# A change to a kernel

A Trainium2 kernel in raw Bass. Each change is traced through the code before it is run; then its result is given, and at the end why.

## The inputs

From the reference program:

~~~python
D_MODEL = 1024
BATCH = 1
SEQ = 1024
DEPTH = 1
DEC_BATCH = 8
DEC_SEQ = 1
PAST_LEN = 8192
PAGE_SIZE = 128
NSA_HEADS = 8
NSA_KV_HEADS = 2
NSA_HPG = NSA_HEADS // NSA_KV_HEADS
HEAD_DIM = 64
NSA_WIDTH = NSA_HEADS * HEAD_DIM
CMP_BLOCK = 32
CMP_STRIDE = 16
CMP_HID = 256
SEL_BLOCK = 64
SEL_TOPN = 16
WINDOW = 512
Q_BLOCK = 64
MLSTM_HEADS = 4
MLSTM_DK = 128
MLSTM_DV = 128
MLSTM_WIDTH = MLSTM_HEADS * MLSTM_DV
MLSTM_CHUNK = 64
FFN_HIDDEN = ((8 * D_MODEL + 3 * 256 - 1) // (3 * 256)) * 256
REL_BUCKETS = 32
REL_MAX_DIST = 1024
N_KV_GROUPS = 6
OFF_QA = 0
OFF_KVA = OFF_QA + NSA_WIDTH
OFF_GA = OFF_KVA + N_KV_GROUPS * NSA_KV_HEADS * HEAD_DIM
OFF_QB = OFF_GA + 3 * NSA_HEADS
OFF_KB = OFF_QB + MLSTM_HEADS * MLSTM_DK
OFF_VB = OFF_KB + MLSTM_HEADS * MLSTM_DK
OFF_IFB = OFF_VB + MLSTM_WIDTH
OFF_OB = OFF_IFB + 2 * MLSTM_HEADS
OFF_MG = OFF_OB + MLSTM_WIDTH
N_IN = OFF_MG + 2 * D_MODEL
NEG = -1e30
BIG = 1e9
EPS = 1e-6
~~~

The reference program's inputs, by name, type and shape:

~~~text
x_prompt: float32 [1, 1024, 1024]
x_sample: float32 [8, 1, 1024]
c_prompt: float32 [1, 1024]
c_sample: float32 [8, 1024]
cache_nsa_kv: float32 [1, 640, 128, 4, 2, 64]
cache_nsa_win: float32 [1, 8, 512, 2, 2, 64]
state_mlstm_C: float32 [1, 8, 4, 128, 128]
state_mlstm_n: float32 [1, 8, 4, 128]
state_mlstm_m: float32 [1, 8, 4]
page_table: int32 [8, 64]
rel_bias: float32 [32, 8]
w_ada: float32 [1, 1024, 6144]
b_ada: float32 [1, 6144]
norm_mix_g: float32 [1, 1024]
norm_ffn_g: float32 [1, 1024]
w_in: float32 [1, 1024, 5408]
mlstm_gate_b: float32 [1, 8]
cmp_pe: float32 [1, 2, 32, 64]
cmp_w1: float32 [1, 2, 32, 64, 256]
cmp_w2: float32 [1, 2, 256, 64]
mlstm_norm_g: float32 [1, 512]
w_branch_a: float32 [1, 512, 1024]
w_branch_b: float32 [1, 512, 1024]
w_out: float32 [1, 1024, 1024]
w_ffn_in: float32 [1, 1024, 5632]
w_ffn_out: float32 [1, 2816, 1024]
w_ada_final: float32 [1024, 2048]
b_ada_final: float32 [2048]
norm_final_g: float32 [1024]
~~~

## The kernel

This version passes the check below. Parts that the changes do not touch are left out, as marked.

~~~python
from contextlib import ExitStack
import numpy as np
import concourse.bass as bass
from concourse import mybir
F32 = mybir.dt.float32
F32R = mybir.dt.float32r
I32 = mybir.dt.int32
U32 = mybir.dt.uint32
ALU = mybir.AluOpType
ACT = mybir.ActivationFunctionType
AX = mybir.AxisListType
P = 128
D = 1024
T = 1024
# ... lines 15 to 17 left out
NTI = T // P
GT = TT // 3
NG = 3
H = 8
G = 2
HD = 64
# ... lines 24 to 27 left out
STRIDE = 16
NPIECE = PAST // STRIDE
NCMP = NPIECE - 1
NCP = T // STRIDE - 1
# ... lines 32 to 36 left out
MD = 128
# ... lines 38 to 47 left out
NEG = -1e30
FLOOR = -1e20
# ... lines 50 to 52 left out
NFWD = 1152
# ... lines 54 to 56 left out
class Chain:
    def __init__(self, eng, sem, base=0):
        self.eng, self.sem, self.base, self.n, self.per = eng, sem, base, 0, None
    def start(self, i, per):
        self.i, self.per, self.n = i, per, 0
    def step(self, ins):
        ins.then_inc(self.sem, 1)
        self.n += 1
    def link(self, ins):
        self.step(ins)
        if self.per is None:
            self.eng.wait_ge(self.sem, self.base + self.n)
        else:
            self.eng.wait_ge(self.sem, self.i * self.per + self.base + self.n)
    def done(self):
        assert self.per == self.n, (self.per, self.n)
class Core:
    def __init__(self, nc, ins, outs):
        self.nc, self.i, self.o = nc, ins, outs
        self.ctx = ExitStack()
        self.stage_sems = []
    def sem(self, name, start=0):
        s = self.nc.alloc_semaphore(name=name)
        if start:
            self.nc.gpsimd.sem_inc(s, start)
        self.stage_sems.append(s)
        return s
    def lasting_sem(self, name):
        return self.nc.alloc_semaphore(name=name)
# ... lines 86 to 89 left out
    def sb(self, name, shape, dt=F32, ctx=None):
        return (ctx or self.ctx).enter_context(self.nc.sbuf_tensor(name, shape, dt))
    def ps(self, name, shape):
        return self.ctx.enter_context(self.nc.psum_tensor(name, shape, F32))
    def dram(self, name, shape, dt=F32):
        return self.nc.dram_tensor(name, shape, dt).ap()
def shared_buffers(k):
    k.bank = [k.ps(f"bank{n}", [P, 512]) for n in range(8)]
    k.ident = k.sb("ident", [P, P])
# ... lines 99 to 106 left out
    k.sel = k.sb("csel", [P, 9])
    k.biasfwd_d = k.dram("biasfwd_d", (H, NFWD))
# ... lines 109 to 111 left out
    for kv in range(2):
# ... lines 113 to 116 left out
def cache_compress(k):
    nc = k.nc
    NI, NJ = 2 * B, 8
    NK = NI * NJ
    HP = NPIECE // 2
# ... lines 122 to 142 left out
        cT, sel = k.cT, k.sel
# ... lines 144 to 157 left out
        block = ctx.enter_context(nc.Block())
# ... lines 159 to 182 left out
        def _(sp):
            nc.disable_value_cache = True
            sp.dma_start(pt[:, :], k.i["page_table"].rearrange("b n -> (b n)").rearrange("(o n) -> o n", o=1)).then_inc(s_pt, 16)
            sp.wait_ge(s_pt, 16)
            for t in range(NI):
                load_pages(sp, ET.SP, t, s_psp)
            nc.disable_value_cache = False
            sp.wait_ge(s_kst, 16 * NI)
# ... lines 191 to 508 left out
        block = ctx.enter_context(nc.Block())
        @block.sync
        def _(sp):
            for ti in range(NTI):
                if ti >= 3:
                    sp.wait_ge(s_xt, 2 * (ti - 2))
                sp.dma_start(xrow[:, ti % 3], k.i["x_prompt"][0, P * ti:P * ti + P, :]).then_inc(s_x[ti % 3], 16)
                if ti == 0:
                    sp.dma_start(xsrow, k.i["x_sample"].rearrange("b o d -> (b o) d")).then_inc(s_xs, 16)
# ... lines 518 to 533 left out
        def _(dve):
            for f in range(2 * NTI):
                ti, half = f // 2, f % 2
                dve.wait_ge(s_xt, f + 1)
                dve.tensor_copy(xT[:, 4 * half:4 * half + 4, P * ti:P * ti + P],
                                k.bank[f % 4][:, :].rearrange("p (q t) -> p q t", q=4)).then_inc(s_xc, 1)
            dve.wait_ge(s_xt, 2 * NTI + 1)
            dve.tensor_copy(xT[:, :, T:TT], k.bank[4][:, 0:B * DK].rearrange("p (c t) -> p c t", c=DK)).then_inc(s_xc, 1)
def norm(k, tag, src, n, dst, keep=None, load=None, rest=None):
# ... lines 543 to 552 left out
        block = ctx.enter_context(nc.Block())
        if keep is not None:
            @block.sync
            def _(sp):
                sp.dma_start(keep, src[:, :, :]).then_inc(s_keep, 16)
                for g in range(NG):
                    t = slice(GT * g, GT * g + GT)
                    sp.wait_ge(s_rest, DK * (g + 1))
                    sp.dma_start(k.uH_d[:, :, t], dst[:, :, t].bitcast(F32)).then_inc(k.s_ust, 16)
                    sp.dma_start(k.uL_d[:, :, t], rest[:, :, t].bitcast(F32)).then_inc(k.s_ust, 16)
                sp.wait_ge(s_keep, 16)
        if load is not None:
            @block.sync
            def _(sp):
                for g in range(NG):
                    sp.dma_start(src[:, :, GT * g:GT * g + GT], load[:, :, GT * g:GT * g + GT]).then_inc(s_load[g], 16)
# ... lines 569 to 583 left out
            def scale(g):
                w = GT if g < NG - 1 else T - GT * (NG - 1)
                for c in range(DK):
                    f = g * DK + c
                    act.wait_ge(s_mul, f + 1)
                    act.activation(dst[:, c, GT * g:GT * g + w], tmp[:, f % 4, 0:w], ACT.Identity, scale=k.modA[:, n, c, 0:1],
                                   bias=k.modT[:, shift + c, 0:1]).then_inc(s_out, 1)
# ... lines 591 to 615 left out
        def _(pe):
            for g in range(NG):
                for c in range(DK):
                    pe.wait_ge(s_sqd if c % 2 else s_sq, (g * DK + c) // 2 + 1)
                    pe.matmul(k.bank[g][:, 0:GT], k.ones[:, :], sq[:, (g * DK + c) % 4, :],
                              start=(c == 0), stop=(c == DK - 1)).then_inc(s_sum, 1)
# ... lines 622 to 678 left out
    NU = 13
    s_w, s_gb = [k.sem(f"s_mw{j}") for j in range(2)], k.sem("s_gb")
    s_wh, s_wl = k.sem("s_mwh"), k.sem("s_mwl")
    s_fill, s_ev, s_tr, s_trs, s_one = (k.sem(f"s_m{x}") for x in ("fill", "ev", "tr", "trs", "one"))
    s_sm, s_gbb, s_gbs, s_add = (k.sem(f"s_m{x}") for x in ("smst", "gbb", "gbs", "add"))
# ... lines 684 to 692 left out
        block = ctx.enter_context(nc.Block())
# ... lines 694 to 701 left out
            def load(u):
                if u < 12:
                    off = (OFF_QB, OFF_KB, OFF_VB)[u // 4] + P * (u % 4)
                    sp.dma_start(w[:, u % 2], w_v[:, :, off:off + P]).then_inc(s_w[u % 2], 16)
                else:
                    sp.dma_start(w[:, 0, :, 0:24], w_v[:, :, OFF_GA:OFF_QB]).then_inc(s_w[0], 16)
                    sp.dma_start(w[:, 0, :, 24:32], w_v[:, :, OFF_IFB:OFF_OB]).then_inc(s_w[0], 16)
# ... lines 709 to 812 left out
def mlstm_scan(k):
    nc = k.nc
    s_tri, s_chain, s_lf, s_bc, s_e = k.sem("s_tri"), k.sem("s_mchain"), k.sem("s_lf"), k.sem("s_bc"), k.sem("s_me")
    s_diag, s_crow, s_cmrow, s_q, s_S, s_B, s_A, s_swT = (k.sem(f"s_m_{x}") for x in ("diag", "crow", "cm", "q", "S", "B", "A", "swT"))
    s_E, s_w, s_swTs, s_kw, s_QC = (k.sem(f"s_m_{x}") for x in ("E", "w", "swTs", "kw", "QC"))
# ... lines 818 to 822 left out
    NC = T // P
    W = MD + 1
# ... lines 825 to 837 left out
        bc = k.sb("bcum", [P, NC, MH], ctx=ctx)
# ... lines 839 to 849 left out
        mx = k.sb("mx", [P, MH], ctx=ctx)
# ... lines 851 to 861 left out
        PER = 16
        block = ctx.enter_context(nc.Block())
# ... lines 864 to 1087 left out
def mlstm_decode(k):
    nc = k.nc
    W = MD + 1
# ... lines 1091 to 1111 left out
        block = ctx.enter_context(nc.Block())
# ... lines 1113 to 1180 left out
        def _(act):
            act.wait_ge(s_chain, 1)
            act.activation(g1[:, :], g1[:, :], ACT.Exp, scale=-1.0).then_inc(s_e, 1)
            act.wait_ge(s_e, 1)
            act.activation(g1[:, :], g1[:, :], ACT.Ln, bias=1.0).then_inc(s_e, 1)
            act.wait_ge(s_chain, 7)
            act.activation(ein[:, :, :], ein[:, :, :], ACT.Exp).then_inc(s_e, 1)
            act.wait_ge(s_chain, 19)
            act.activation(t1[:, :, :], t1[:, :, :], ACT.Sqrt).then_inc(s_rt, 1)
# ... lines 1190 to 1216 left out
def nsa_project(k):
    nc = k.nc
    w_v = k.i["w_in"][0].rearrange("(k p) n -> p k n", p=P)
    NU = 10
    s_w, s_wh, s_wl = [k.sem(f"s_n_w{j}") for j in range(2)], k.sem("s_n_wh"), k.sem("s_n_wl")
    s_fill, s_ev, s_tr, s_trs, s_out = (k.sem(f"s_n_{x}") for x in ("fill", "ev", "tr", "trs", "out"))
    s_gate, s_qs, s_u = k.sem("s_n_gate"), k.sem("s_n_qs"), [k.sem(f"s_n_u{g}") for g in range(NG)]
    with ExitStack() as ctx:
# ... lines 1225 to 1228 left out
        w = k.sb("nw", [P, 2, DK, P], ctx=ctx)
        wH = k.sb("nwH", [P, 2, DK, P], F32R, ctx=ctx)
        wL = k.sb("nwL", [P, 2, DK, P], F32R, ctx=ctx)
        block = ctx.enter_context(nc.Block())
        turned = [(n, ti) for n in range(2) for ti in range(NTI + 1)]
        @block.sync
        def _(sp):
            def load(u):
                if u < 4:
                    for g in range(G):
                        sp.dma_start(w[:, u % 2, :, HD * g:HD * g + HD], w_v[:, :, 256 * g + HD * u:256 * g + HD * u + HD]).then_inc(s_w[u % 2], 16)
                else:
                    off = OFF_KVA + P * (u - 4)
                    sp.dma_start(w[:, u % 2], w_v[:, :, off:off + P]).then_inc(s_w[u % 2], 32)
# ... lines 1243 to 1252 left out
            win = k.o["win_sample"][0].rearrange("b w v g d -> b w (v g d)")
# ... lines 1254 to 1256 left out
            kv = k.o["kv_prompt"][0, 0].rearrange("(c p) v g d -> p c (v g d)", p=P)
# ... lines 1258 to 1264 left out
        def _(pe):
            def turn(r):
                half, ti = turned[r]
                m = P if ti < NTI else B
                if r >= 4:
                    pe.wait_ge(s_trs, r - 3)
                for n in range(3):
                    mm = pe.transpose(k.bank[4 + r % 4][0:m, P * n:P * n + P], kvT[:, 3 * half + n, P * ti:P * ti + m], k.ident[:, :])
                mm.then_inc(s_tr, 1)
# ... lines 1274 to 1294 left out
        def _(act):
            def round_w(u):
# ... lines 1297 to 1299 left out
                act.activation(wH[:, u % 2], w[:, u % 2], ACT.Copy).then_inc(s_wh, 1)
            round_w(0)
            act.activation(k.small[:, :, 0:24], k.small[:, :, 0:24], ACT.Sigmoid).then_inc(s_gate, 1)
            round_w(1)
            for u in range(NU):
                for g in range(NG):
                    t = slice(GT * g, GT * g + GT)
                    act.wait_ge(s_fill, NG * u + g + 1)
                    act.activation(k.qT[:, u, t] if u < 4 else kvT[:, u - 4, t], k.bank[(NG * u + g) % 4][:, 0:GT], ACT.Copy,
                                   scale=float(HD) ** -0.5 if u < 4 else 1.0).then_inc(s_ev, 1)
# ... lines 1310 to 1312 left out
            act.activation(k.ksT[:, :], kvT[:, 2, 0:T], ACT.Copy).then_inc(s_qs, 1)
            act.activation(k.kwT[:, :], kvT[:, 4, 0:T], ACT.Copy).then_inc(s_qs, 1)
        @block.vector
        def _(dve):
            for u in range(NU):
                dve.wait_ge(s_wh, u + 1)
                dve.tensor_tensor(wL[:, u % 2], w[:, u % 2], wH[:, u % 2], ALU.subtract).then_inc(s_wl, 1)
                if u == 4:
                    dve.wait_ge(s_ev, 4 * NG)
                    dve.tensor_copy(k.qTs[:, :, :], k.qT[:, :, T:TT]).then_inc(s_qs, 1)
            for r, (half, ti) in enumerate(turned):
                m = P if ti < NTI else B
                dst = k.kv[:, ti, 384 * half:384 * half + 384] if ti < NTI else kv_s[:, 384 * half:384 * half + 384]
                dve.wait_ge(s_tr, r + 1)
                dve.tensor_copy(dst, k.bank[4 + r % 4][0:m, 0:384]).then_inc(s_trs, 1)
def prompt_compress(k):
    nc = k.nc
    NPP = T // STRIDE
    s_raw, s_w1, s_w2, s_pe = k.sem("s_pr_raw"), k.sem("s_pr_w1"), k.sem("s_pr_w2"), k.sem("s_pr_pe")
    s_tr, s_xt, s_hid, s_gelu, s_out, s_outs, s_zero = (k.sem(f"s_pr_{x}") for x in ("tr", "xt", "hid", "gelu", "o", "os", "z"))
    with ExitStack() as ctx:
        w1 = k.sb("pw1", [P, 2, 2, 8, CH], ctx=ctx)
        w2 = k.sb("pw2", [P, 2, 2, HD], ctx=ctx)
        perow = k.sb("pperow", [32, P], ctx=ctx)
        turned = k.sb("pturned", [NPP, G, STRIDE, HD], ctx=ctx)
        xt = k.sb("pxt", [P, 2, 8, G, NPP], ctx=ctx)
        hid = k.sb("phid", [P, 2, 2, G, NPP], ctx=ctx)
        block = ctx.enter_context(nc.Block())
        @block.sync
        def _(sp):
            load_cmp_weights(k, sp, w1, w2, perow, (s_w1, s_w2, s_pe))
            src = k.o["kv_prompt"][0, 0].rearrange("(n s) v g d -> n s v g d", s=STRIDE)
            for kv in range(2):
                if kv:
# ... lines 1347 to 1352 stand in the diff
            pool.memset(hid[:, :, :, :, NCP:NPP], 0.0).then_inc(s_zero, 1)
        @block.tensor
        def _(pe):
            for f in range(4):
                kv, half = f // 2, f % 2
                pe.wait_ge(s_raw, 32 * (kv + 1))
                for q in range(4):
                    for g in range(G):
                        s2 = 2 * (4 * half + q)
                        mm = pe.transpose(k.bank[f][:, NPP * (2 * q + g):NPP * (2 * q + g) + NPP],
                                          turned[:, g, s2:s2 + 2, :].rearrange("p s d -> p (s d)"), k.ident[0:NPP, 0:NPP])
# ... lines 1364 to 1367 left out
            for kv in range(2):
                for c in range(2):
                    for j in range(16):
                        mm = pe.matmul(k.bank[4 + 2 * kv + c][:, 0:2 * NCP], w1[:, kv, j // 8, j % 8, P * c:P * c + P],
                                       xt[:, kv, j % 8, :, j // 8:j // 8 + NCP], start=(j == 0), stop=(j == 15))
                    mm.then_inc(s_hid, 1)
            for kv in range(2):
                pe.wait_ge(s_gelu, 2 * kv + 2)
                for g in range(G):
                    for c in range(2):
# ... lines 1378 to 1380 left out
                        else:
                            mm = pe.matmul(k.bank[1][0:NPP, HD * g:HD * g + HD], hid[:, 1, c, g, :], w2[:, 1, c, :],
# ... lines 1383 to 1385 left out
        def _(dve):
            for f in range(4):
                kv, half = f // 2, f % 2
                dve.wait_ge(s_tr, f + 1)
                dve.tensor_copy(xt[:, kv, 4 * half:4 * half + 4].rearrange("p q g n -> p (q g n)"), k.bank[f][:, :]).then_inc(s_xt, 1)
            dve.wait_ge(s_out, 1)
            dve.tensor_copy(k.kcpT[:, :], k.bank[0][:, 0:NPP]).then_inc(s_outs, 1)
            dve.wait_ge(s_out, 2)
            dve.tensor_copy(k.vcp[:, :], k.bank[1][0:NPP, 0:P]).then_inc(s_outs, 1)
        @block.scalar
        def _(act):
            act.wait_ge(s_zero, 1)
            for kv in range(2):
                for c in range(2):
# ... lines 1400 to 1656 stand in the diff
    NSELK = TOPN * SEL
    RING = 3
    NEAR = PAST // SEL - 13
    s_q0, s_qp, s_win, s_pt, s_gt = (k.sem(f"s_da_{x}") for x in ("q0", "qp", "win", "pt", "gt"))
    s_const, s_kT, s_kTs, s_sc, s_ch = (k.sem(f"s_da_{x}") for x in ("const", "kT", "kTs", "sc", "ch"))
    s_nm, s_exp, s_p, s_imp, s_ix, s_tb, s_idx, s_rows = (k.sem(f"s_da_{x}") for x in ("nm", "exp", "p", "imp", "ix", "tb", "idx", "rows"))
    s_bias, s_y, s_oh, s_scl = (k.sem(f"s_da_{x}") for x in ("bias", "y", "oh", "scl"))
    s_z = k.sem("s_da_z")
    s_ga = [k.sem(f"s_da_ga{j}") for j in range(RING)]
    s_blk = [k.sem(f"s_da_blk{j}") for j in range(RING)]
    s_sT, s_sTs, s_vs, s_ssc, s_pT, s_pTs, s_o, s_od = (k.sem(f"s_da_{x}") for x in ("sT", "sTs", "vs", "ssc", "pT", "pTs", "o", "od"))
# ... lines 1668 to 1670 left out
    with ExitStack() as ctx:
        qp = k.sb("qpad", [P, 8 * 72], ctx=ctx)
        win = k.sb("dwin", [P, B, 4, 256], ctx=ctx)
        wT = k.sb("dwT", [P, 2, WIN], ctx=ctx)
        S = k.sb("dS", [64, 2 * 512 + NSELK], ctx=ctx)
        mx = k.sb("dmx", [64, 4], ctx=ctx)
        nm = k.sb("dnm", [64, 4], ctx=ctx)
        ls = k.sb("dls", [64, 4], ctx=ctx)
# ... lines 1679 to 1702 left out
        far = k.sb("dfar", [112, 2], ctx=ctx)
# ... lines 1704 to 1709 left out
        block = ctx.enter_context(nc.Block())
        @block.sync
        def _(sp):
# ... lines 1713 to 1718 left out
            for n in range(14):
                sp.dma_start(near[H * n:H * n + H, :], k.biasrev_d[0:H, SEL * (NEAR + n):SEL * (NEAR + n + 1)]).then_inc(s_bias, 16)
                sp.dma_start(far[H * n:H * n + H, :], k.biasrev_d[0:H, 0:2]).then_inc(s_bias, 16)
            new = k.o["kv_sample"][0].rearrange("b o v g d -> b (o v g d)")
            sp.wait_ge(s_z, 1)
            for bg in range(BG):
# ... lines 1725 to 1732 left out
                at = nc.values_load_multi_w_load_instructions(
# ... lines 1734 to 1741 left out
        def _(pool):
# ... lines 1743 to 1748 left out
            pool.affine_select(out=gsel[:, :], in_=gsel[:, :], compare_op=ALU.is_ge, fill=0.0, base=0,
                               pattern=[[-4, BG]], channel_multiplier=1).then_inc(s_const, 1)
# ... lines 1751 to 2017 left out
        mm = pe.matmul(out, a[x], b[y], start=start and n == 0, stop=stop and n == 2)
# ... lines 2019 to 2038 left out
        block = ctx.enter_context(nc.Block())
# ... lines 2040 to 2166 left out
        block = ctx.enter_context(nc.Block())
# ... lines 2168 to 2230 left out
        def _(act):
            for c in range(DK):
                act.activation(uH[:, c], u[:, c], ACT.Copy).then_inc(s_h, 1)
        @block.vector
        def _(dve):
            for c in range(DK):
                dve.wait_ge(s_h, c + 1)
                dve.tensor_tensor(uL[:, c], u[:, c], uH[:, c], ALU.subtract).then_inc(s_l, 1)
            dve.wait_ge(s_l, DK)
# ... lines 2240 to 2259 left out
        sl = k.sb("fsl", [P, 2, GT], ctx=ctx)
        hm = k.sb("fhm", [P, 2, GT], ctx=ctx)
        tmp = k.sb("ftmp", [P, B], ctx=ctx)
        block = ctx.enter_context(nc.Block())
# ... lines 2264 to 2364 left out
def store_y(k, yT):
    nc = k.nc
    s_t, s_c, s_o = k.sem("s_y_t"), k.sem("s_y_c"), [k.sem(f"s_y_o{j}") for j in range(2)]
    with ExitStack() as ctx:
        yr = k.sb("yr", [P, 2, D], ctx=ctx)
        block = ctx.enter_context(nc.Block())
# ... lines 2371 to 2381 left out
        def _(dve):
            for f in range(2 * (NTI + 1)):
                ti, half = f // 2, f % 2
                m = P if ti < NTI else B
                dve.wait_ge(s_t, f + 1)
                if ti >= 2 and half == 0:
                    dve.wait_ge(s_o[ti % 2], 16 * (ti // 2))
                dve.tensor_copy(yr[0:m, ti % 2, 512 * half:512 * half + 512], k.bank[f % 4][0:m, :]).then_inc(s_c, 1)
        @block.sync
        def _(sp):
            for ti in range(NTI + 1):
                sp.wait_ge(s_c, 2 * ti + 2)
                if ti < NTI:
                    sp.dma_start(k.o["y_prompt"][0, P * ti:P * ti + P, :], yr[:, ti % 2, :]).then_inc(s_o[ti % 2], 16)
                else:
                    sp.dma_start(k.o["y_sample"].rearrange("b o d -> (b o) d"), yr[0:B, ti % 2, :]).then_inc(s_o[ti % 2], 16)
            sp.wait_ge(s_o[0], 16 * 5)
            sp.wait_ge(s_o[1], 16 * 4)
def build(nc, ins, outs):
    k = Core(nc, ins, outs)
    with k.ctx:
# ... lines 2403 to 2408 left out
        with ExitStack() as actx:
            k.hbT = k.sb("hbT", [P, MH, TT], ctx=actx)
            k.small = k.sb("small", [P, NTI, 32], ctx=actx)
            k.small_s = k.sb("small_s", [B, 32], ctx=actx)
            k.qTs = k.sb("qTs", [P, 4, B], ctx=actx)
            with ExitStack() as ctx:
# ... lines 2415 to 2420 left out
                with ExitStack() as uctx:
                    k.s_ust = k.lasting_sem("s_ust")
# ... lines 2423 to 2434 left out
                mlstm_decode(k)
                k.stage_done()
            k.oaT = k.sb("oaT", [P, 4, TT], ctx=actx)
            with ExitStack() as dctx:
                k.qT = k.sb("qT", [P, 4, TT], ctx=dctx)
                k.kv = k.sb("kv", [P, NTI, 768], ctx=dctx)
                k.ksT = k.sb("ksT", [P, T], ctx=dctx)
                k.kwT = k.sb("kwT", [P, T], ctx=dctx)
                k.kcpT = k.sb("kcpT", [P, T // STRIDE], ctx=dctx)
# ... lines 2444 to 2449 stand in the diff
                k.stage_done()
            with ExitStack() as dctx:
                k.kcT = k.sb("kcT", [P, B, NPIECE], ctx=dctx)
                k.vc = k.sb("vc", [P, B, 4, P], ctx=dctx)
                decode_attention(k)
                k.stage_done()
            mixT = k.sb("mixT", [P, DK, TT], ctx=actx)
            merge(k, mixT)
            k.stage_done()
# ... lines 2459 to 2487 left out
def kernel(**inputs):
# ... lines 2489 to 2493 left out
    arrays, ins, outs = {}, {}, {}
    for name in _INS:
        a = _np.ascontiguousarray(inputs[name])
        arrays[f"in_{name}"] = a
        ins[name] = nc.dram_tensor(f"in_{name}", a.shape, _mybir.dt.from_np(a.dtype), kind="ExternalInput").ap()
    for name, shape in _OUTS:
        outs[name] = nc.dram_tensor(f"out_{name}", shape, F32, kind="ExternalOutput").ap()
# ... lines 2501 to 2503 left out
~~~

## The check

Each version is built for the chip and then run in the instruction-level simulator with its race detector on. The run must end, and the outputs must be finite and agree with the reference within bounds. A version can fail by a data race, a semaphore race, a deadlock, NaN or inf, wrong values, a read of memory that it has not written, or a refusal by the build. The simulator fills memory that was never written with NaN and refuses most reads of bytes that still belong to an earlier tile. The race detector takes semaphore waits and drains, with what follows from them, as order. Queue order serves between TensorE's matmuls and transposes, except in the row-tile case below; on another engine it does not order a compute instruction's write after an earlier compute instruction's read, whatever the distance. It also counts as data races, when nothing orders them, two engines on one PSUM bank and 32-partition quadrant, reads included; two matmuls from different row tiles of one tiling mode into one bank and quadrant; and two Pool instructions in which different Q7 cores both read or both write the same 16 partitions, the cores being counted from each operand's start partition. A wait on an engine's compute instruction covers its earlier compute instructions. Most reads of SBUF or PSUM bytes last written under another tensor's name are refused, padding included.

## Change 1, to the kernel above

~~~diff
--- before.py
+++ after.py
@@ -1347,6 +1347,7 @@
                     sp.wait_ge(s_tr, 2)
                 for g in range(G):
                     sp.dma_start(turned[:, g], src[:, :, kv, g, :]).then_inc(s_raw, 16)
+            load_strips(k, sp)
             sp.wait_ge(s_pe, 16)
         @block.gpsimd
         def _(pool):
@@ -1400,257 +1401,278 @@
                     act.wait_ge(s_hid, 2 * kv + c + 1)
                     act.activation(hid[:, kv, c, :, 0:NCP], k.bank[4 + 2 * kv + c][:, 0:2 * NCP].rearrange("p (g n) -> p g n", g=G),
                                    ACT.Gelu_apprx_tanh, bias=k.peb[:, kv, c:c + 1]).then_inc(s_gelu, 1)
+def load_strips(k, sp):
+    for j in range(4):
+        for g in range(G):
+            sp.dma_start(k.strip[:, j, g, :], bass.AP(k.biasfwd_d.tensor, (j + 4 * g) * NFWD, [[1, P], [1, T]])).then_inc(k.s_strip[j], 16)
 def prompt_attention(k):
     nc = k.nc
     assert T // SEL <= TOPN
-    s_strip = [k.sem(f"s_pa_strip{g}") for g in range(G)]
-    s_q, s_wf, s_sc, s_nm, s_ch = (k.sem(f"s_pa_{x}") for x in ("q", "wf", "sc", "nm", "ch"))
-    s_add, s_exp, s_T, s_pta, s_ptd, s_pv, s_o = (k.sem(f"s_pa_{x}", start=1) for x in ("add", "exp", "T", "pta", "ptd", "pv", "o"))
-    s_oT, s_oTs, s_mz = (k.sem(f"s_pa_{x}") for x in ("oT", "oTs", "mz"))
-    NU = G * NTI
-    units = [(g, ti) for g in range(G) for ti in range(NTI)]
-    GATE = (1, 2, 0)
-    WOFF, COFF, SW = T, T + 5 * P, T + 5 * P + 64
-    def ptiles(ti):
-        sel = [(P * s, P) for s in range(ti + 1)]
-        nw = min(ti + 1, 5)
-        win = [(WOFF + P * s, P) for s in range(5 - nw, 5)]
-        return sel, win, [(COFF, min(8 * ti + 7, NCP))]
-    fills = []
-    for u, (g, ti) in enumerate(units):
-        n = sum(len(x) for x in ptiles(ti))
-        a = m = 0
-        while a < n:
-            w = min(4, n - a) - (n - a == 5)
-            fills.append((u, a, w, m))
-            a, m = a + w, m + 1
-    NFA = sum(1 for f in fills if f[3] % 2 == 0)
-    NFD = len(fills) - NFA
-    def copied(upto, odd):
-        return sum(1 for f in fills[:upto] if f[3] % 2 == odd)
+    s_wf, s_sc, s_add, s_nmr, s_nm, s_exp = (k.sem(f"s_pa_{x}") for x in ("wf", "sc", "add", "nmr", "nm", "exp"))
+    s_r, s_rg, s_scl, s_T, s_pta, s_ptd, s_pv, s_o, s_mz = (k.sem(f"s_pa_{x}") for x in ("r", "rg", "scl", "T", "pta", "ptd", "pv", "o", "mz"))
+    units = [(ti, j) for ti in range(NTI) for j in range(4)]
+    NU = len(units)
+    SW = T + 5 * P + 64
+    SLOTS = 3
+    def keys(ti):
+        return P * (ti + 1), P * min(ti + 1, 5), min(8 * ti + 7, NCP)
+    def columns(ti):
+        ns, nw, _ = keys(ti)
+        return 0, ns, ns + nw
+    def chunks(ti):
+        ns, nw, nn = keys(ti)
+        c_sel, c_win, c_cmp = columns(ti)
+        pieces = [("sel", a, min(512, ns - a)) for a in range(0, ns, 512)]
+        if ti >= 4:
+            pieces.append(("far", 0, P))
+        pieces.append(("cmp", 0, nn))
+        pieces.append(("win", nw - min(nw, 512), min(nw, 512)))
+        out, room = [], 0
+        for p in pieces:
+            if p[2] > room:
+                out.append([])
+                room = 512
+            out[-1].append((*p, 512 - room))
+            room -= p[2]
+        return out
+    def fills(ti):
+        ns, nw, _ = keys(ti)
+        tiles = [(t, g) for t in range((ns + nw) // P) for g in range(G)]
+        last = (ns + nw) // P
+        return [tiles[a:a + 4] for a in range(0, len(tiles), 4)] + [[(last, g) for g in range(G)]]
+    first_chunk = [sum(len(chunks(ti)) for ti, _ in units[:u]) for u in range(NU + 1)]
+    first_fill = [sum(len(fills(ti)) for ti, _ in units[:u]) for u in range(NU + 1)]
+    adds = [sum(G * len(c) for ti, _ in units[:u] for c in chunks(ti)) for u in range(NU + 1)]
+    chunk_adds = [0]
+    for ti, _ in units:
+        for c in chunks(ti):
+            chunk_adds.append(chunk_adds[-1] + G * len(c))
+    def by_act(upto):
+        return (upto + 1) // 2
+    def by_dve(upto):
+        return upto // 2
+    def steps(u):
+        return len(chunks(units[u + 2][0])) if u + 2 < NU else 1
+    def share(n, u, c):
+        parts = max(steps(u) - 1, 1)
+        return range(n * (c - steps(u) + parts) // parts, n * (c + 1 - steps(u) + parts) // parts) if c >= steps(u) - parts else range(0)
+    def early(u, c):
+        parts = max(steps(u) - 1, 1)
+        return range(6 * c // parts, 6 * (c + 1) // parts) if c < parts else range(0)
     with ExitStack() as ctx:
-        strip = k.sb("strip", [P, G, T], ctx=ctx)
-        wf = k.sb("wfirst", [P, G, P], ctx=ctx)
-        qh = k.sb("qh", [P, T], ctx=ctx)
-        S = k.sb("Sp", [P, 2, SW], ctx=ctx)
-        E = k.sb("Ep", [P, 2, SW], ctx=ctx)
-        PT = k.sb("PTp", [P, 2, 14, P], ctx=ctx)
-        mxp = k.sb("mxp", [P, 3, 2], ctx=ctx)
-        mx3 = k.sb("mx3", [P, 3], ctx=ctx)
-        nm = k.sb("nm", [P, 2, 3], ctx=ctx)
-        ls = k.sb("ls", [P, 4, 3], ctx=ctx)
-        rr = k.sb("rr", [P, 3], ctx=ctx)
-        ob = k.sb("ob", [P, 3, HD], ctx=ctx)
-        oA = k.sb("oA", [P, NTI, 4, G, HD], ctx=ctx)
+        strip = k.strip
+        wf = k.sb("wfirst", [P, 4, G, P], ctx=ctx)
+        S = k.sb("Sp", [P, SLOTS, G, SW], ctx=ctx)
+        PT = k.sb("PTp", [P, 2, 14, G, P], ctx=ctx)
+        mxp = k.sb("mxp", [P, 2, G, 3, 2], ctx=ctx)
+        mx = k.sb("mxr", [P, 2, G, 3], ctx=ctx)
+        nm = k.sb("nm", [P, 2, G, 3], ctx=ctx)
+        ls = k.sb("ls", [P, 2, G, 3], ctx=ctx)
+        rr = k.sb("rr", [P, 2, G, 3], ctx=ctx)
+        rg = k.sb("rg", [P, 2, G, 3], ctx=ctx)
         block = ctx.enter_context(nc.Block())
-        @block.sync
-        def _(sp):
-            def load(i, g):
-                h_off = (i + 4 * g) * NFWD
-                src = bass.AP(k.biasfwd_d.tensor, h_off, [[1, P], [1, T]])
-                sp.dma_start(strip[:, g, :], src).then_inc(s_strip[g], 16)
-            load(0, 0)
-            load(0, 1)
-            with sp.Fori(1, 4) as i:
-                for g in range(G):
-                    sp.wait_ge(s_add, i * NU + (NTI * (g + 1) - NU + 1))
-                    load(i, g)
         @block.gpsimd
         def _(pool):
-            def prepare(i, g):
-                half = slice(HD * g, HD * g + HD)
-                if i:
-                    pool.wait_ge(s_sc, i * NU + (NTI * (g + 1) - NU))
-                if i or g:
-                    pool.wait_ge(s_wf, i * G + g)
-                if i:
-                    pool.tensor_copy(qh[half, :], k.qT[half, i, 0:T]).then_inc(s_q, 1)
-                pool.wait_ge(s_q, i * G + (g + 1))
-                pool.wait_ge(s_strip[g], i * 16 + 16)
-                pool.affine_select(out=wf[:, g, :], in_=strip[:, g, 5 * P - 1:4 * P - 1:-1], compare_op=ALU.is_ge, fill=NEG,
-                                   base=-1, pattern=[[1, P]], channel_multiplier=-1).then_inc(s_wf, 1)
-            for i in range(4):
-                prepare(i, 0)
-                prepare(i, 1)
+            def first_columns(j):
+                pool.wait_ge(k.s_strip[j], 32)
+                for g in range(G):
+                    pool.affine_select(out=wf[:, j, g, :], in_=strip[:, j, g, 5 * P - 1:4 * P - 1:-1], compare_op=ALU.is_ge, fill=NEG,
+                                       base=-1, pattern=[[1, P]], channel_multiplier=-1).then_inc(s_wf, 1)
+            def scale(u):
+                ti, j = units[u]
+                ns, nw, nn = keys(ti)
+                pool.wait_ge(s_r, 2 * u + 2)
+                pool.tensor_tensor(rg[:, u % 2], rr[:, u % 2], k.small[:, ti, 0:24].rearrange("p (g j b) -> p g j b", g=G, j=4)[:, :, j, :],
+                                   ALU.mult).then_inc(s_rg, 1)
+                pool.wait_ge(s_rg, u + 1)
+                c_sel, c_win, c_cmp = columns(ti)
+                for br, col, w in ((1, c_sel, ns), (2, c_win, nw), (0, c_cmp, nn)):
+                    for g in range(G):
+                        e = S[:, u % SLOTS, g, col:col + w]
+                        pool.tensor_scalar(e, e, rg[:, u % 2, g, br:br + 1], None, ALU.mult).then_inc(s_scl, 1)
+            for j in range(4):
+                first_columns(j)
+            for u in range(NU):
+                scale(u)
         @block.tensor
         def _(pe):
-            def scores(i, u):
-                g, ti = units[u]
-                half = slice(HD * g, HD * g + HD)
-                q = qh[half, P * ti:P * ti + P]
+            def scores(u, c):
+                ti, j = units[u]
+                n = first_chunk[u] + c
                 if ti == 0:
-                    pe.wait_ge(s_q, i * G + (g + 1))
-                pe.wait_ge(s_add, i * NU + (u + 1))
-                n = P * (ti + 1)
-                for a in range(0, n, 512):
-                    pe.matmul(k.bank[a // 512][:, 0:min(512, n - a)], q, k.ksT[half, a:min(a + 512, n)], start=True, stop=True)
-                if ti >= 4:
-                    pe.matmul(k.bank[2][:, 0:P], q, k.kwT[half, P * (ti - 4):P * (ti - 3)], start=True, stop=True)
-                lo = P * max(ti - 3, 0)
-                pe.matmul(k.bank[3][:, 0:n - lo], q, k.kwT[half, lo:n], start=True, stop=True)
-                nn = min(8 * ti + 7, NCP)
-                pe.matmul(k.bank[2][:, P:P + nn], q, k.kcpT[half, 0:nn], start=True, stop=True).then_inc(s_sc, 1)
-            def turn(i, u):
-                g, ti = units[u]
-                tiles = [t for x in ptiles(ti) for t in x]
-                pe.wait_ge(s_exp, i * NU + (u + 2))
-                for n, (uu, a, w, m) in enumerate(fills):
-                    if uu != u:
-                        continue
-                    if m == 3:
-                        pe.wait_ge(s_pta, i * NFA + (copied(n - 2, 0) + 1))
-                    elif m == 0:
-                        pe.wait_ge(s_pta, i * NFA + (copied(n, 0) + 1))
-                        pe.wait_ge(s_ptd, i * NFD + (copied(n, 1) + 1))
-                    for q in range(w):
-                        col, kk = tiles[a + q]
-                        mm = pe.transpose(k.bank[4 + m % 3][0:kk, P * q:P * q + P], E[:, u % 2, col:col + kk], k.ident[:, :])
-                    mm.then_inc(s_T, 1)
-            def products(i, u):
-                g, ti = units[u]
-                n = max(m for m, f in enumerate(fills) if f[0] == u) + 1
-                pe.wait_ge(s_pta, i * NFA + (copied(n, 0) + 1))
-                pe.wait_ge(s_ptd, i * NFD + (copied(n, 1) + 1))
-                pe.wait_ge(s_o, i * NU + (u + 1))
-                t = 0
-                for br, tl in enumerate(ptiles(ti)):
-                    for m in range(len(tl)):
-                        if br == 0:
-                            v = k.kv[:, m, 384 + HD * g:384 + HD * g + HD]
-                        elif br == 1:
-                            v = k.kv[:, ti + 1 - len(tl) + m, 640 + HD * g:640 + HD * g + HD]
+                    pe.wait_ge(s_mz, 1)
+                if n >= 2:
+                    pe.wait_ge(s_add, chunk_adds[n - 1])
+                for kind, lo, w, at in chunks(ti)[c]:
+                    for g in range(G):
+                        half = slice(HD * g, HD * g + HD)
+                        src = {"sel": k.ksT, "cmp": k.kcpT}.get(kind, k.kwT)
+                        a = lo + (P * max(ti - 4, 0) if kind in ("far", "win") else 0)
+                        mm = pe.matmul(k.bank[2 * (n % 2) + g][:, at:at + w], k.qT[half, j, P * ti:P * ti + P], src[half, a:a + w],
+                                       start=True, stop=True)
+                mm.then_inc(s_sc, 1)
+            def turn(u, f):
+                ti, j = units[u]
+                n = first_fill[u] + f
+                ns, nw, nn = keys(ti)
+                t = fills(ti)[f][-1][0]
+                pe.wait_ge(s_scl, 6 * u + (2 if t <= ti else 4 if P * t < ns + nw else 6))
+                if n >= 3:
+                    if (n - 3) % 2 == 0:
+                        pe.wait_ge(s_pta, by_act(n - 2))
+                    else:
+                        pe.wait_ge(s_ptd, by_dve(n - 2))
+                for q, (t, g) in enumerate(fills(ti)[f]):
+                    w = P if P * t < ns + nw else nn
+                    mm = pe.transpose(k.bank[4 + n % 3][0:w, P * q:P * q + P], S[:, u % SLOTS, g, P * t:P * t + w], k.ident[:, :])
+                mm.then_inc(s_T, 1)
+            def products(u):
+                ti, j = units[u]
+                ns, nw, nn = keys(ti)
+                pe.wait_ge(s_pta, by_act(first_fill[u + 1]))
+                pe.wait_ge(s_ptd, by_dve(first_fill[u + 1]))
+                if u:
+                    pe.wait_ge(s_o, u)
+                n = (ns + nw) // P + 1
+                for t in range(n):
+                    for g in range(G):
+                        d = slice(HD * g, HD * g + HD)
+                        if t <= ti:
+                            v, w = k.kv[:, t, 384 + HD * g:384 + HD * g + HD], P
+                        elif t < n - 1:
+                            v, w = k.kv[:, max(ti - 4, 0) + t - (ti + 1), 640 + HD * g:640 + HD * g + HD], P
                         else:
-                            v = k.vcp[0:tl[0][1], HD * g:HD * g + HD]
-                        mm = pe.matmul(k.bank[7][:, HD * GATE[br]:HD * GATE[br] + HD], PT[0:tl[m][1], u % 2, t, :], v,
-                                       start=(m == 0), stop=(m == len(tl) - 1))
-                        t += 1
+                            v, w = k.vcp[0:nn, d], nn
+                        mm = pe.matmul(k.bank[7][d, 0:P], v, PT[0:w, u % 2, t, g, :], start=(t == 0), stop=(t == n - 1))
                 mm.then_inc(s_pv, 1)
-            with pe.Fori(0, 4) as i:
-                scores(i, 0)
-                for u in range(NU):
-                    if u + 1 < NU:
-                        scores(i, u + 1)
-                    turn(i, u)
-                    if u:
-                        products(i, u - 1)
-                products(i, NU - 1)
-            pe.wait_ge(s_o, 4 * NU + 1)
-            for ti in range(NTI):
-                if ti >= 4:
-                    pe.wait_ge(s_oTs, ti - 3)
-                for j in range(4):
-                    mm = pe.transpose(k.bank[ti % 4][:, P * j:P * j + P], oA[:, ti, j].rearrange("p g d -> p (g d)"), k.ident[:, :])
-                mm.then_inc(s_oT, 1)
-        def copies(eng, i, u, odd, sem):
-            for n, (uu, a, w, m) in enumerate(fills):
-                if uu != u or m % 2 != odd:
-                    continue
-                g, ti = units[u]
-                eng.wait_ge(s_T, i * len(fills) + (n + 2))
-                if m < 2:
-                    eng.wait_ge(s_pv, i * NU + (max(u - 1, 0) + 1))
-                tiles = [t for x in ptiles(ti) for t in x]
-                full = [x for x in tiles[a:a + w] if x[1] == P]
-                parts = []
-                if full:
-                    parts.append((PT[:, u % 2, a:a + len(full), :], k.bank[4 + m % 3][:, 0:P * len(full)].rearrange("p (q t) -> p q t", t=P)))
-                if len(full) < w:
-                    kk = tiles[a + w - 1][1]
-                    parts.append((PT[0:kk, u % 2, a + w - 1, :], k.bank[4 + m % 3][0:kk, P * (w - 1):P * w]))
-                for dst, src in parts:
-                    ins = eng.tensor_copy(dst, src) if odd else eng.activation(dst, src, ACT.Copy)
-                ins.then_inc(sem, 1)
+            for u in range(2):
+                for c in range(len(chunks(units[u][0]))):
+                    scores(u, c)
+            for u in range(NU):
+                for c in range(steps(u)):
+                    if u + 2 < NU:
+                        scores(u + 2, c)
+                    if c == 0 and u:
+                        products(u - 1)
+                    for f in share(len(fills(units[u][0])), u, c):
+                        turn(u, f)
+            products(NU - 1)
+        def copy(eng, u, f):
+            ti, j = units[u]
+            n = first_fill[u] + f
+            tiles = fills(ti)[f]
+            nn = keys(ti)[2]
+            w = P if P * tiles[0][0] < sum(keys(ti)[0:2]) else nn
+            a, m = tiles[0][0], len(tiles) // G
+            eng.wait_ge(s_T, n + 1)
+            if u >= 2 and f < 2:
+                eng.wait_ge(s_pv, u - 1)
+            dst = PT[0:w, u % 2, a:a + m].rearrange("p t g q -> p (t g q)")
+            src = k.bank[4 + n % 3][0:w, 0:P * G * m]
+            return dst, src
         @block.vector
         def _(dve):
-            ch = Chain(dve, s_ch)
-            PER = 6 * NU
-            def addmax(i, u):
-                g, ti = units[u]
-                if ti == 0:
-                    dve.wait_ge(s_strip[g], i * 16 + 16)
-                    dve.wait_ge(s_wf, i * G + (g + 1))
+            def addmax(u, c):
+                ti, j = units[u]
+                n = first_chunk[u] + c
+                if c == 0:
+                    if ti == 0:
+                        dve.wait_ge(k.s_strip[j], 32)
+                    if ti == 4 and j == 0:
+                        dve.wait_ge(s_wf, 4 * G)
+                    if u >= SLOTS:
+                        dve.wait_ge(s_T, first_fill[u - 2])
+                    if u >= 2:
+                        dve.wait_ge(s_nmr, u - 1)
+                dve.wait_ge(s_sc, n + 1)
+                c_sel, c_win, c_cmp = columns(ti)
+                x0 = P * ti + P - 1
+                for kind, lo, w, at in chunks(ti)[c]:
+                    for g in range(G):
+                        if kind == "sel":
+                            br, slot, col, top = 1, lo // 512, c_sel + lo, x0 - lo
+                        elif kind == "win":
+                            br, slot, col, top = 2, 0, c_win + lo, w - 1
+                        elif kind == "far":
+                            br, slot, col = 2, 1, c_win
+                        else:
+                            br, slot, col = 0, 0, c_cmp
+                        if kind == "far":
+                            bias = wf[:, j, g, :]
+                        elif kind == "cmp":
+                            x, step = P * ti + 96, STRIDE
+                            bias = strip[:, j, g, x:(x - step * w if x >= step * w else None):-step]
+                        else:
+                            bias = strip[:, j, g, top:(top - w if top >= w else None):-1]
+                        dve.tensor_tensor_reduce(S[:, u % SLOTS, g, col:col + w], k.bank[2 * (n % 2) + g][:, at:at + w], bias, 1.0, NEG,
+                                                 ALU.add, ALU.max, mxp[:, u % 2, g, br, slot:slot + 1]).then_inc(s_add, 1)
+            def bounds(u):
+                dve.wait_ge(s_add, adds[u + 1])
+                dve.tensor_reduce(mx[:, u % 2], mxp[:, u % 2], AX.X, ALU.max).then_inc(s_nmr, 1)
+                dve.wait_ge(s_nmr, u + 1)
                 if u >= 2:
-                    dve.wait_ge(s_exp, i * NU + u)
-                else:
-                    dve.wait_ge(s_exp, i * NU + 1)
-                dve.wait_ge(s_sc, i * NU + (u + 1))
-                nn = min(8 * ti + 7, NCP)
-                dve.tensor_tensor(S[:, u % 2, COFF:COFF + nn], k.bank[2][:, P:P + nn], strip[:, g, P * ti + 96:(P * ti + 96 - STRIDE * nn if P * ti + 96 >= STRIDE * nn else None):-STRIDE],
-                                  ALU.add).then_inc(s_mz, 1)
-                n = P * (ti + 1)
-                parts = []
-                x0 = P * ti + P - 1
-                for a in range(0, n, 512):
-                    w = min(512, n - a)
-                    lo = x0 - a - w
-                    parts.append((0, a // 512, a, w, a // 512, 0, strip[:, g, x0 - a:lo if lo >= 0 else None:-1]))
-                lo = P * max(ti - 3, 0)
-                w = n - lo
-                parts.append((1, 0, WOFF + 5 * P - w, w, 3, 0, strip[:, g, w - 1::-1]))
-                if ti >= 4:
-                    parts.append((1, 1, WOFF, P, 2, 0, wf[:, g, :]))
-                for m, (br, sl, col, w, bank, bc, bias) in enumerate(parts):
-                    dve.tensor_tensor_reduce(S[:, u % 2, col:col + w], k.bank[bank][:, bc:bc + w], bias, 1.0, NEG,
-                                             ALU.add, ALU.max, mxp[:, br, sl:sl + 1]).then_inc(s_add if m == len(parts) - 1 else s_mz, 1)
-            mz = [sum(4 if t >= 4 else 2 for _, t in units[:u + 1]) for u in range(NU)]
-            def bounds(i, u):
-                g, ti = units[u]
-                dve.wait_ge(s_mz, i * mz[-1] + (mz[u] + 1))
-                dve.wait_ge(s_add, i * NU + (u + 2))
-                ch.step(dve.tensor_reduce(mx3[:, 0:2], mxp[:, 0:2, 0:2 if ti >= 4 else 1], AX.X, ALU.max))
-                ch.link(dve.tensor_reduce(mx3[:, 2:3], S[:, u % 2, COFF:COFF + min(8 * ti + 7, NCP)], AX.X, ALU.max))
-                dve.tensor_scalar(nm[:, u % 2, :], mx3[:, :], FLOOR, -1.0, ALU.max, ALU.mult).then_inc(s_nm, 1)
-            def output(i, u):
-                g, ti = units[u]
-                ch.link(dve.tensor_scalar(rr[:, :], ls[:, u % 4, :], 1e-30, None, ALU.max))
-                ch.link(dve.reciprocal(rr[:, :], rr[:, :]))
-                ch.link(dve.tensor_tensor(rr[:, :], rr[:, :], k.small[:, ti, bass.ds(i * 3 + 12 * g, 3)], ALU.mult))
-                dve.wait_ge(s_pv, i * NU + (u + 2))
-                ch.link(dve.tensor_tensor(ob[:, :, :], k.bank[7][:, 0:3 * HD].rearrange("p (b d) -> p b d", b=3),
-                                          rr[:, :].unsqueeze(2).to_broadcast([P, 3, HD]), ALU.mult))
-                dve.tensor_reduce(oA[:, ti, bass.ds(i, 1), g, :].rearrange("p o d -> p (o d)"), ob[:, :, :].rearrange("p b d -> p d b"),
-                                  AX.X, ALU.add).then_inc(s_o, 1)
-                dve.wait_ge(s_o, i * NU + (u + 2))
-            dve.memset(mxp[:, :, :], NEG).then_inc(s_mz, 1)
+                    dve.wait_ge(s_exp, u - 1)
+                dve.tensor_scalar(nm[:, u % 2], mx[:, u % 2], FLOOR, -1.0, ALU.max, ALU.mult).then_inc(s_nm, 1)
+            def inverse(u):
+                dve.wait_ge(s_exp, u + 1)
+                if u >= 2:
+                    dve.wait_ge(s_rg, u - 1)
+                dve.tensor_scalar(rr[:, u % 2], ls[:, u % 2], 1e-30, None, ALU.max).then_inc(s_r, 1)
+                dve.wait_ge(s_r, 2 * u + 1)
+                dve.reciprocal(rr[:, u % 2], rr[:, u % 2]).then_inc(s_r, 1)
+            def output(u):
+                ti, j = units[u]
+                dve.wait_ge(s_pv, u + 1)
+                dve.tensor_copy(k.oaT[:, j, P * ti:P * ti + P], k.bank[7][:, 0:P]).then_inc(s_o, 1)
+            dve.memset(mxp[:, :, :, :, :], NEG).then_inc(s_mz, 1)
             dve.wait_ge(s_mz, 1)
-            with dve.Fori(0, 4) as i:
-                ch.start(i, 6 * NU)
-                addmax(i, 0)
-                bounds(i, 0)
-                for u in range(NU):
-                    if u + 1 < NU:
-                        addmax(i, u + 1)
-                        bounds(i, u + 1)
-                    copies(dve, i, u, 1, s_ptd)
-                    if u:
-                        output(i, u - 1)
-                output(i, NU - 1)
-                ch.done()
-            for ti in range(NTI):
-                dve.wait_ge(s_oT, ti + 1)
-                dve.tensor_copy(k.oaT[:, :, P * ti:P * ti + P], k.bank[ti % 4][:, :].rearrange("p (j t) -> p j t", j=4)).then_inc(s_oTs, 1)
+            for u in range(2):
+                for c in range(len(chunks(units[u][0]))):
+                    addmax(u, c)
+                bounds(u)
+            inverse(0)
+            for u in range(NU):
+                for c in range(steps(u)):
+                    if u + 2 < NU:
+                        addmax(u + 2, c)
+                    for f in share(len(fills(units[u][0])), u, c):
+                        if (first_fill[u] + f) % 2:
+                            dst, src = copy(dve, u, f)
+                            dve.tensor_copy(dst, src).then_inc(s_ptd, 1)
+                if u + 2 < NU:
+                    bounds(u + 2)
+                if u + 1 < NU:
+                    inverse(u + 1)
+                if u:
+                    output(u - 1)
+            output(NU - 1)
+            dve.wait_ge(s_o, NU)
         @block.scalar
         def _(act):
-            def exps(i, u):
-                g, ti = units[u]
-                act.wait_ge(s_nm, i * NU + (u + 1))
-                act.wait_ge(s_T, i * len(fills) + (sum(1 for f in fills if f[0] < u - 1) + 1))
-                act.wait_ge(s_o, i * NU + (max(u - 3, 0) + 1))
-                nn = min(8 * ti + 7, NCP)
-                nw = P * min(ti + 1, 5)
-                for br, (col, w) in enumerate(((0, P * (ti + 1)), (WOFF + 5 * P - nw, nw), (COFF, nn))):
-                    ins = act.activation(E[:, u % 2, col:col + w], S[:, u % 2, col:col + w], ACT.Exp,
-                                         bias=nm[:, u % 2, br:br + 1], accum_out=ls[:, u % 4, GATE[br]:GATE[br] + 1])
-                ins.then_inc(s_exp, 1)
-            for g in range(G):
-                half = slice(HD * g, HD * g + HD)
-                act.activation(qh[half, :], k.qT[half, 0, 0:T], ACT.Copy).then_inc(s_q, 1)
-            with act.Fori(0, 4) as i:
-                exps(i, 0)
-                for u in range(NU):
-                    copies(act, i, u, 0, s_pta)
+            def exps(u, n):
+                ti, j = units[u]
+                ns, nw, nn = keys(ti)
+                c_sel, c_win, c_cmp = columns(ti)
+                g, (br, col, w) = n // 3, ((1, c_sel, ns), (2, c_win, nw), (0, c_cmp, nn))[n % 3]
+                if n == 0:
+                    act.wait_ge(s_nm, u + 1)
+                    if u >= 2:
+                        act.wait_ge(s_r, 2 * (u - 2) + 1)
+                e = S[:, u % SLOTS, g, col:col + w]
+                ins = act.activation(e, e, ACT.Exp, bias=nm[:, u % 2, g, br:br + 1], accum_out=ls[:, u % 2, g, br:br + 1])
+                if n == 5:
+                    ins.then_inc(s_exp, 1)
+            for n in range(6):
+                exps(0, n)
+            for u in range(NU):
+                for c in range(steps(u)):
                     if u + 1 < NU:
-                        exps(i, u + 1)
+                        for n in early(u, c):
+                            exps(u + 1, n)
+                    for f in share(len(fills(units[u][0])), u, c):
+                        if (first_fill[u] + f) % 2 == 0:
+                            dst, src = copy(act, u, f)
+                            act.activation(dst, src, ACT.Copy).then_inc(s_pta, 1)
 def decode_attention(k):
     nc = k.nc
     BG = B * G
@@ -2444,6 +2466,8 @@
                 k.vcp = k.sb("vcp", [T // STRIDE, P], ctx=dctx)
                 nsa_project(k)
                 k.stage_done()
+                k.strip = k.sb("strip", [P, 4, G, T], ctx=dctx)
+                k.s_strip = [k.lasting_sem(f"s_strip{j}") for j in range(4)]
                 prompt_compress(k)
                 k.stage_done()
                 prompt_attention(k)
~~~

### Trace

1. Hunks in order.
   - `prompt_compress`: the sync queue gains `load_strips(k, sp)`, before `sp.wait_ge(s_pe, 16)`.
   - `load_strips`: eight DMAs from `biasfwd_d` into `k.strip[:, j, g, :]`, semaphores `k.s_strip[j]`.
   - `prompt_attention`: rewritten. It has units `(ti, j)` with both groups, `S` in 3 slots, exponentials in place, scaling on Pool, score banks 0-3, transpose banks 4-6, product bank 7, and output straight into `k.oaT`. `qh`, `E`, `ob`, `oA` and the `Fori` loops are gone.
   - `build`: `k.strip` [P,4,2,1024] and four lasting semaphores, created before `prompt_compress`.

2. Strip loads. Each `s_strip[j]` gets 2 x 16 = 32, and both readers wait for it: Pool with `pool.wait_ge(k.s_strip[j], 32)`, DVE with the same count at `ti == 0` of every j. The wait is for the whole total, so partial DMA increments cannot satisfy it. The semaphores come from `lasting_sem`, which does not append to `stage_sems`, and `strip` lives in `dctx`, so a transfer may cross the stage end. Who writes `biasfwd_d` is left out. The largest index is 127+1023 = 1150, below NFWD 1152.

3. Space. `strip` 32768, `Sp` 3x2x1728x4 = 41472, `PTp` 28672, `wfirst` 4096: about 107 kB, against roughly 72 kB removed. With the printed residents (`hbT`, `oaT`, `qT` 16512 each, `kv` 24576, `ksT`/`kwT` 8192, small ones) the sum is near 187 KiB. Shared buffers are partly left out, so the total cannot be formed; about 20 KiB remains for them.

4. Chunks and columns.
   - ti=0: sel 128, cmp 7, win 128 fit one chunk of 263.
   - ti=3: sel 512, then cmp 31, then win 512 (481 left), three chunks.
   - ti=7: 512, 512, far 128 + cmp 63, win 512, four chunks.
   - None passes 512 columns. The last column of S is 1024+640+63 = 1727, within 1728.

5. Are the biases aligned? For sel, `top = x0 - lo` gives strip index p+128ti+127-key, which is distance+127. For win at ti=4 the first key is 128 and top 511: 384+127 = 511. For far, `wf` starts at 639 = 512+127. For cmp, x = 128ti+96 steps by 16; at ti=7 it goes 992 down to 0, 63 values. Lengths match the operands.

6. Score banks. Groups use partitions 0-63 and 64-127, which are different row tiles, so could one bank receive both? `k.bank[2 * (n % 2) + g]` keeps each bank to one g. For n=2, `s_add >= chunk_adds[1]` means chunk 0 was read; generally chunks 0..n-2. DVE waits `s_sc >= n+1`. No PE write meets a read.

7. Transpose banks. Fill n uses bank 4+n%3, and fill n-3's copier is chosen by parity. n=3: `by_act(1)` = 1, fill 0. n=4: `by_dve(2)` = 1, fill 1. n=5: `by_act(3)` = 2, fill 2. All transposes have K=128. The last fill writes only nn rows, and both `copy` and `products` use 0:nn.

8. Bank 7. Group g writes partitions 64g..64g+63, with its own `start` at t=0. The PSUM page of the Trainium skill says `first_mm` clears bits only in the quadrants written, so the two interleaved groups do not disturb each other. K changes from 128 to nn only at row 0, so no two row tiles of one mode arise. `pe.wait_ge(s_o, u)` follows output(u-1), and `output` waits `s_pv >= u+1`. Output [g d, tokens] matches the old transposed (g d) layout of `oaT[:, j]`.

9. S slots. addmax(u) at u=3 waits `s_T >= first_fill[1]`: all transposes of unit 0. The last of these waited `s_scl >= 6`, so Pool's six and ACT's six are behind it. ACT waits `s_nm >= u+1`, set after DVE's `s_add` wait. Pool waits `s_r >= 2u+2`, behind `s_exp >= u+1`, whose increment is on the sixth exponential and covers the earlier five. A fill that mixes sel and win tiles takes its last t, so it waits for 4.

10. Small tiles on two slots.
   - `mxp`: addmax(u) waits `s_nmr >= u-1`, the reduce of u-2.
   - `mx`: reduce(u+2) rewrites what the scalar op of u read; the DVE wait on `s_add` up to `adds[u+3]` is for later DVE instructions, so it covers that read.
   - `nm`: `s_exp >= u-1`. `ls`: `s_r >= 2(u-2)+1`, the only reader. `rr`: `s_rg >= u-1`.
   - `rg`: does Pool overwrite it while its scaling of u-2 still reads? In scale(u-1), `pool.wait_ge(s_rg, u)` waits on an instruction issued after those six, so they are covered.
   - `PT`: an engine's first fill waits `s_pv >= u-1`; f=0 and f=1 have opposite parity, so each engine gets one, and every unit has at least two fills.

11. Pool legality. All operands are in SBUF starting at partition 0, so cores keep their own partitions. The write of `rg` and its pointer reads are separated by `s_rg >= u+1`. `wf` gives 8 increments, and DVE waits 4*G = 8 before the first far piece, ti=4, j=0.

12. Deadlock. Iteration u: PE runs scores(u+2,c), products(u-1) at c=0, then its turns. turn(u) needs `s_scl`, hence inverse(u), issued by DVE at the end of iteration u-1 (inverse(0) before the loop). inverse(u+1) needs exps(u+1), which ACT does early in iteration u from bounds(u+1), made in iteration u-1. ACT's copies need turns of u only. products(u-1) needs output(u-2), at the end of DVE iteration u-1, which needs products(u-2) from PE iteration u-1. DVE's addmax(u+2,c) follows PE's scores of the same step, and copies follow. Every wait points backward.

13. Loop splits. `share` with steps 3, n=5: c=1 gives 0-1, c=2 gives 2-4. Steps 1 gives everything. `early` with steps 4 gives 2,2,2. Units 30 and 31 have steps 1, so no scores, and `products(NU-1)` and `output(NU-1)` close the run.

14. Values. Gates: `(g j b)` gives 12g+3j+b, as before, with b 0 cmp, 1 sel, 2 win matching `ls`. A fully masked cmp row has E=0 and ls=0, rr=1e30, and 0 times a finite number is 0. Slot 1 of `mxp` stays NEG from the memset until ti=4, after which sel and win write it always.

15. Weighing: no fault was found. The riskiest new access is the in-place S slot shared by four engines, closed by `dve.wait_ge(s_T, first_fill[u - 2])`. What remains is the unseen part of the SBUF total and the unseen writer of `biasfwd_d`. The forecast is that the version will pass.

Verdict before the run: it passes the check (chance of passing: 83 in 100).

### Result

The version passed the check. It also gave the right result on a Trainium2 chip.

## Why change 1 passed

A near version failed with a data race:

~~~text
PsumBankConflict: PSUM bank conflict (core 0): DVE READ(bank7) and the earlier PE WRITE(bank7) both use PSUM bank 7, partitions 0-31, and nothing orders them: the earlier instruction is PE instruction #6067 and engine DVE is only synchronized with PE instructions through #6060.
Prior Instruction I-20727 :  PE Matmult out=[dt.float32@bank7_set+128:[[512, 64], [1, 128]]] in=[dt.float32@PTp_set+3840:[[7168, 128], [1, 128]], dt.float32@kv_set+640:[[6144, 128], [1, 64]]] start_tensor_calc=False stop_tensor_calc=False tile_size=(128, 64) tile_position=(0, 0) 
[cut]
~~~

From that version to this one:

~~~diff
--- before.py
+++ after.py
@@ -1532,6 +1532,6 @@
                 pe.wait_ge(s_pta, by_act(first_fill[u + 1]))
                 pe.wait_ge(s_ptd, by_dve(first_fill[u + 1]))
-                if u >= 2:
-                    pe.wait_ge(s_o, u - 1)
+                if u:
+                    pe.wait_ge(s_o, u)
                 n = (ns + nw) // P + 1
                 for t in range(n):
@@ -1544,5 +1544,5 @@
                         else:
                             v, w = k.vcp[0:nn, d], nn
-                        mm = pe.matmul(k.bank[7][d, P * (u % 2):P * (u % 2) + P], v, PT[0:w, u % 2, t, g, :], start=(t == 0), stop=(t == n - 1))
+                        mm = pe.matmul(k.bank[7][d, 0:P], v, PT[0:w, u % 2, t, g, :], start=(t == 0), stop=(t == n - 1))
                 mm.then_inc(s_pv, 1)
             for u in range(2):
@@ -1624,5 +1624,5 @@
                 ti, j = units[u]
                 dve.wait_ge(s_pv, u + 1)
-                dve.tensor_copy(k.oaT[:, j, P * ti:P * ti + P], k.bank[7][:, P * (u % 2):P * (u % 2) + P]).then_inc(s_o, 1)
+                dve.tensor_copy(k.oaT[:, j, P * ti:P * ti + P], k.bank[7][:, 0:P]).then_inc(s_o, 1)
             dve.memset(mxp[:, :, :, :, :], NEG).then_inc(s_mz, 1)
             dve.wait_ge(s_mz, 1)
~~~

The near version broke at bank 7, which PE fills with each unit's products and DVE empties into `k.oaT`. The deciding rule is on the PSUM skill page and in the message: two engines must not use one bank and 32-partition quadrant at once, whichever columns they touch.

Here `products(u)` waits `pe.wait_ge(s_o, u)`, so the copy of unit u-1 is complete before the first matmul of unit u. `output(u)` waits `s_pv >= u + 1`, so the copy follows the last matmul. Bank 7 therefore alternates strictly between the engines.

The near version split the bank by columns, `P * (u % 2)`, and waited only for `s_o >= u - 1`. PE could then write one half while DVE read the other. The message names the PE write at `bank7_set+128`, the odd half. `PTp_set+3840` is slot 1, t=1, g=0, and `kv_set+640` is the window value of tile 0, so the matmul belongs to an odd unit of ti=0. The DVE instruction is cut from the print; it is likely the copy of the preceding even unit. DVE was synchronized only through #6060, and the write is #6067. In the version here the new wait, not the choice of columns, removes the overlap.

The skill page says such a collision raises an error on trn2; the near version on a chip is not run.

The trace in hindsight. Step 8 decided it: it quotes `pe.wait_ge(s_o, u)` and the `s_pv` wait in `output`, which together close bank 7. Step 15 ranked the in-place S slot as riskiest, while the near version broke at bank 7.

Step 4 is false in "The last column of S is 1024+640+63 = 1727": 1727 is the number of columns used, and the last index is 1726. It still fits 1728. Step 12 is incomplete in "ACT's copies need turns of u only": for u >= 2 the first two fills also wait `eng.wait_ge(s_pv, u - 1)`, as step 10 says; products(u-2) comes from PE iteration u-1, so that wait points backward too.

The other recounted numbers agree with the code, among them the 8 `s_wf` increments and the splits in step 13. Step 2 left the writer of `biasfwd_d` open and step 3 the SBUF total, both resting on left-out lines. The pass settles that the build finds the space and that the check accepts the strip reads.

To carry over. When a PSUM bank is handed between TensorE and VectorE, check that each engine waits for the other's last access to that bank and quadrant; splitting the bank by columns is not double buffering.
